# A change to a kernel

A Trainium2 kernel in raw Bass. Each change is traced through the code before it is run; then its result is given, and at the end why.

## The inputs

From the reference program:

~~~python
D_MODEL = 1024
BATCH = 1
SEQ = 256
DEPTH = 1
MIX_WIDTH = D_MODEL
HEAD_DIM = 64
ATTN_WIDTH = MIX_WIDTH // 2
N_Q_HEADS = ATTN_WIDTH // HEAD_DIM
N_KV_HEADS = 2
KV_GROUP = N_Q_HEADS // N_KV_HEADS
KV_WIDTH = N_KV_HEADS * HEAD_DIM
WINDOW = 128
ATTN_BLOCK = 128
LRU_WIDTH = MIX_WIDTH - ATTN_WIDTH
LRU_BLOCKS = 8
LRU_BLOCK_W = LRU_WIDTH // LRU_BLOCKS
CONV_WIDTH = 4
LRU_C = 8.0
IN_SPLITS = [ATTN_WIDTH, ATTN_WIDTH + KV_WIDTH, ATTN_WIDTH + 2 * KV_WIDTH, ATTN_WIDTH + 2 * KV_WIDTH + LRU_WIDTH]
IN_COLS = ATTN_WIDTH + 2 * KV_WIDTH + 2 * LRU_WIDTH
N_EXPERTS = 32
TOP_K = 4
D_EXPERT = D_MODEL
SWIGLU_LIMIT = 7.0
SWIGLU_ALPHA = 1.702
MOE_BLOCK = 256
EPS = 1e-6
DEPTH_2 = 2
GRID_W = 64
ROPE_THETA = 10000.0
Q_BLOCK = 128
MLA_HEADS = 8
MLA_Q_LORA = 256
MLA_KV_LORA = 128
MLA_NOPE = 64
MLA_ROPE = 32
MLA_V = 64
MLA_QK = MLA_NOPE + MLA_ROPE
GQA_HEADS = 8
GQA_KV_HEADS = 2
GQA_HEAD_DIM = 64
POOL_WINDOWS = (2, 4, 8, 16)
POOL_GROUPS = 4
POOL_GROUP = 128
CONV_W = 3
def setup_inputs(seed=0):
    out = dict(first_inputs(seed))
    for name, value in second_inputs(seed + 1).items():
        if name != "x":
            out[name + "_2"] = value
    return out
def setup_inputs(seed=0):
    import zlib
    import numpy as np
    out = dict(_drawn_inputs(seed))
    spreads = {}
    factors = {'b_rg_a': 8.0,
     'b_rg_x': 8.0,
     'sinks': 8.0,
     'b_router': 3.63,
     'b_gu': 6.686,
     'b_down': 8.0,
     'mla_q_norm_g_2': 6.686,
     'mla_q_head_g_2': 7.095,
     'mla_k_head_g_2': 6.75,
     'gqa_q_head_g_2': 8.0,
     'gqa_k_head_g_2': 8.0,
     'ffn_conv_b_2': 5.591}
    for name, (base, spread) in spreads.items():
        noise = np.random.default_rng([zlib.crc32(name.encode()), seed]).standard_normal(out[name].shape)
        drawn = base * np.exp(spread * noise) if base else spread * noise
        out[name] = __import__('jax').numpy.asarray(drawn.astype(out[name].dtype))
    for name, factor in factors.items():
        out[name] = (out[name] * factor).astype(out[name].dtype)
    return out
~~~

## The kernel

This version passes the check below. Parts that the changes do not touch are left out, as marked.

~~~python
from contextlib import ExitStack
import numpy as np
import concourse.bass as bass
from concourse import mybir
F32 = mybir.dt.float32
F32R = mybir.dt.float32r
I32 = mybir.dt.int32
U32 = mybir.dt.uint32
ALU = mybir.AluOpType
ACT = mybir.ActivationFunctionType
AX = mybir.AxisListType
P = 128
# ... lines 13 to 18 left out
NH = 8
# ... lines 20 to 22 left out
MQ = 96
# ... lines 24 to 62 left out
class Fills:
    def __init__(self, order, nbanks, first=0):
        self.order = [(x[0], x[1], x[2] if len(x) > 2 else first + n % nbanks) for n, x in enumerate(order)]
        self.index = {name: n for n, (name, _, _) in enumerate(self.order)}
        self.count = {"act": 0, "dve": 0}
        self.drain, self.prior, last = [], [], {}
        for n, (_, who, bank) in enumerate(self.order):
# ... lines 70 to 73 left out
    def bank(self, name):
        return self.order[self.index[name]][2]
    def full(self, name):
        return self.index[name] + 1
# ... lines 78 to 155 left out
VEC2 = {"attn_norm": 8, "q_norm": 2, "kv_norm": 1, "q_head": 1, "k_head": 1, "gq_head": 1, "gk_head": 1,
# ... lines 157 to 163 left out
def build(nc, dram, out, stop=None):
# ... lines 165 to 173 left out
    with ctx:
# ... lines 175 to 196 left out
        def v2(name, i=None):
            o, w = V2[name]
            return vec2[:, o:o + w] if i is None else vec2[:, o + i:o + i + 1]
# ... lines 200 to 228 left out
        layer = [("w_lat", 8 * 416), ("w_gq0", 8 * 256), ("w_gq1", 8 * 256), ("w_po0", 8 * 256),
                 ("w_gkv", 8 * 384), ("w_po1", 8 * 256), ("ga0", 8 * 256), ("ga1", 8 * 256), ("w_uq", 2 * 768), ("w_ukv", 1024), ("ga2", 8 * 256),
                 ("pool_w", 4 * P)] + [(f"ga{n}", 8 * 256) for n in range(3, NG - NI)] \
# ... lines 232 to 235 left out
        LAY_LAST = {"w_lat": "ckv", "w_gq0": "gq0", "w_gkv": "gk",
                    "w_uq": "uq3", "w_ukv": "uv1", "pool_w": "pl1", "up0": "up1"}
# ... lines 238 to 349 left out
        sg_full, sg_ready = signal("sg_full", R), signal("sg_ready", R)
        y_full, y_ready = signal("y_full", R), signal("y_ready", R)
        combined = signal("combined", R)
        pick_ready, pickg_ready = signal("pick_ready", 1), signal("pickg_ready", 1)
        bias_split, bias_ready, sel_ready = signal("bias_split"), signal("bias_ready"), signal("sel_ready", 1)
        e_chain = signal("expert_dve_chain", 3 * R)
        fin_chain = signal("final_dve_chain")
        x2_ready = signal("x2_ready")
        fin_full = signal("fin_full")
        xin_ready = signal("xin_ready")
        take = Carve(spare=True)
        L = {}
        tail = Carve()
        tail.areas[0][1] = HEAP - 3 * DT * T - 96
        assert tail.areas[0][1] >= SPLIT - (RING - LRING)
        take.areas[0][2] = tail.areas[0][1]
        L["sq"], L["rs"], L["mk"] = tail(NH, T), tail(NH, T), tail(NH, T)
        L["stat"], L["rq"] = tail(3, 8), tail(4, 2 * NH)
        xgain = L["mk"]
        xg2_end = SPLIT - (RING - LRING)
        xgain2 = heap[:, xg2_end - DT * T:xg2_end].rearrange("p (a b) -> p a b", a=DT)
        gu_at = V1["b_gu"][0]
        c2 = vec1[:, gu_at:gu_at + T]
        gain0 = vec1[:, gu_at + T + DT * (NL + 1):gu_at + T + DT * (NL + 2)]
        gains = vec1[:, gu_at + T:gu_at + T + DT * (NL + 1)].rearrange("p (l k) -> p l k", k=DT)
        L["cq"], L["ckv"], L["krope"] = take(2, T), take(T), take(T)
        L["gq"], L["gk"], L["gv"] = take(4, T), take(2, T), take(TT, P)
        L["pool"] = take(4, T + 2 * PAD)
        L["sumA"], L["sumB"] = take(T + 2 * PAD), take(T + 2 * PAD)
        L["mq"], L["mv"] = take(NH, T), take(TT, 512)
        L["gates"] = take(24, T)
        turned_at = [take(4, T) for _ in range(3)][0:2]
        turned_g = L["gates"][:, 20:24, :], L["gates"][:, 14:16, :]
        turned_k = L["rs"]
        rgk = L["rq"][:, 3, :].rearrange("p (a b) -> p a b", a=TT)[:, :, 0:4]
        o_hi = [h_hi[:, 0:4, :], h_hi[:, 4:8, :], f_hi[:, 4:8, :]]
        o_lo = [h_lo[:, 0:4, :], h_lo[:, 4:8, :], f_hi[:, 8:12, :]]
        merged_hi, merged_lo = f_hi[:, 12:20, :], f_lo[:, 0:8, :]
        L["p"] = L["rs"].rearrange("p a b -> p (a b)")[:, 0:3 * 512].rearrange("p (a b) -> p a b", a=3)
        L["pT"] = L["sq"].rearrange("p a b -> p (a b)").rearrange("p (a b) -> p a b", a=4)
        L["h"] = L["mq"]
        summed = L["sq"], L["mk"]
        h_full = L["mk"]
        ff_t = L["rs"][:, 4:8, :]
        conv_t = L["mk"]
        silu_t = L["sq"]
        up_t = [L["sq"][:, 4:6, :], L["sq"][:, 6:8, :]]
        heads = [f"m{h}" for h in range(NH)] + [f"g{h}" for h in range(NH)]
        order = [("ss1", "dve"), ("cq", "dve"), ("ckv", "dve"), ("gq0", "dve"), ("gq1", "dve"), ("po0", "act"),
# ... lines 399 to 407 stand in the diff
        for i in range(2 * NH + 3):
            if i < 2 * NH:
                order.append((f"s_{att[i]}", "act"))
            if 2 <= i < 2 * NH + 2:
                order.append((f"t_{att[i - 2]}", "act"))
            if i < 4:
                order.append((f"ga{i + 8}", "act"))
            if i >= 4 and i % 2 == 0:
                order.append((f"o_{att[i - 4]}", "dve"))
        order += [(f"br{2 * h + r}{b}", "dve") for h in range(2) for b in BR for r in range(2)]
        order += [(f"wo{i}", "dve") for i in range(4)] + [("ss2", "dve")]
        order += [(f"up{f}", "dve") for f in range(FT)] + [(f"dn{i}", "dve", b) for i, b in enumerate(DOWN_BANKS)]
        LF = Fills(order, 8)
        assert len({LF.bank(x) for x in ("dn0", "dn1", "dn2", "dn3", "up20", "up21")}) == 6
        assert LF.bank("ss1") != LF.bank("dn3") and LF.bank("cq") not in [LF.bank(f"dn{i}") for i in (1, 2, 3)]
        lay_full = signal("lay_full", len(order))
        lay_drained = {"act": signal("lay_drained_act", LF.count["act"]),
                       "dve": signal("lay_drained_dve", LF.count["dve"])}
        l_dchain = signal("layer_dve_chain", LCH["dve"])
        l_pchain = signal("layer_pool_chain", LCH["pool"])
        S = {name: signal(f"l_{name}", per) for name, per in {
            "vecs": 1, "sq1": 4, "var1": 1, "std1": 2, "xg": 2 * DT, "h1": 7, "lsq": 1, "lvar": 1, "lstd": 1, "lat": 1,
            "gsq": 1, "gvar": 1, "gstd": 1, "rope_g": 1, "qvar": 1, "qstd": 1,
            "ksq": 1, "kvar": 1, "kstd": 1, "rope_m": 3, "krope": 1, "mixed": 1,
            "swapped_g": 8 * 16, "swapped_q": 4 * 16, "swapped_k": 2 * 16,
            "nmax": 2 * NH, "fold": 2, "pnorm": 2 * NH, "merged": 4, "sq2": 4, "var2": 1, "std2": 1,
            "h2": 2, "vals": FT, "conv": FT, "silu": FT, "ffact": FT,
            "hfull": 2, "hhi": 16, "whi": NW + FT + 10, "wlo": NW + FT + 10, "wused": 8, "fhi": FT, "flo": FT}.items()}
        def unit(n):
            if n < FT:
                src = piece(lay_stream, f"up{n // 2}", 8, 2)[:, :, :, P * (n % 2):P * (n % 2 + 1)]
                name, src = f"up{n // 2}", src.rearrange("p k g n -> p (k g) n")
            else:
                i, c = divmod(n - FT, 3)
                name = f"down{i}{c}"
                src = piece(lay_stream, name, min(DN_K, FT - DN_K * c))
            shape = src.shape
            hi, lo = (x[:, n % 2, 0:shape[1] * shape[2]].rearrange("p (a b) -> p a b", a=shape[1]) for x in (w_hi, w_lo))
            before = n - 2
            if before < 2:
                free = (lay_full, LF.full("wo3"))
            elif before < FT:
                free = (lay_full, LF.full(f"up{before}"))
            else:
                i, c = divmod(before - FT, 3)
                free = (lay_full, LF.full(f"dn{i}")) if c == 2 else (S["wused"], 2 * i + c + 1)
            return name, src, hi, lo, free
        def early_unit(n):
            name, rows = (FIRST[n], DT) if n < NI else (f"ga{n - NI}", DT) if n < NG else (f"br{BR[(n - NG) % 3]}{(n - NG) // 3}", 4) if n < NG + NB else \
# ... lines 457 to 459 left out
        def used(name):
# ... lines 461 to 464 left out
            if name.startswith("ga"):
# ... lines 466 to 473 left out
        def partners(eng, pairs, half, first, last, done):
            for dst, src in pairs:
                for lo in range(first, last, 2 * half):
                    for a, b in ((lo, lo + half), (lo + half, lo)):
                        eng.dma_start(dst[a:a + half], src[b:b + half]).then_inc(done.sem, 16)
# ... lines 479 to 492 left out
        def _(sp):
# ... lines 494 to 573 left out
            def load_layer(l, names, before):
# ... lines 575 to 578 left out
                for name in names:
# ... lines 580 to 622 left out
                    elif name.startswith("ga"):
# ... lines 624 to 657 left out
        def _(pe):
# ... lines 659 to 1074 left out
            for l in range(NL):
                def lay(name):
                    return opened(LF, lay_drained, name, l)
                def arrived(name):
                    pe.wait_ge(*lay_in.here(name, l))
                def tiles(name, w, cols, x, nk=DT, parts=P):
                    b = halves(lay(name), parts)
# ... lines 1082 to 1085 left out
                def squares(name, ones, x, groups, parts=P):
                    b = halves(lay(name), parts)
# ... lines 1088 to 1090 left out
                def done(sig, n=1):
                    pe.wait_ge(S[sig].sem, S[sig].at(n, l))
# ... lines 1093 to 1102 left out
                def split_tile(out, w, cols, x, nk, first=False):
                    hi, lo = w
                    for k in range(nk):
                        if first and k % 4 == 0:
                            done("h1", 2 + k // 4)
# ... lines 1108 to 1112 left out
                def by_unit(name, n):
                    done("wlo", n + 1)
                    b = halves(lay(name))
# ... lines 1116 to 1118 left out
                def gates(n):
                    by_unit(f"ga{n}", NI + n)
# ... lines 1121 to 1123 left out
                ss1 = lay("ss1")
                b = halves(lay("cq"))
                for k in range(DT):
                    done("xg", k + 1)
# ... lines 1128 to 1130 left out
                    if k == DT - 3:
                        if l == 0:
                            final_squares()
                        done("sq1", 4)
                        done("fold", 1)
# ... lines 1136 to 1138 left out
                b = halves(lay("ckv"))
# ... lines 1140 to 1145 left out
                by_unit("po0", 1)
                arrived("w_gkv")
                w = piece(lay_stream, "w_gkv", 8)
                done("h1")
                b = halves(lay("gv"))
                for a in range(2):
                    last = product(b[:, a, 0:P], lambda k: L["h"][:, k, P * a:P * (a + 1)],
                                   lambda k: w[:, k, 256:384], DT)
                last.then_inc(lay_full.sem, 1)
                by_unit("gk", 2)
                by_unit("po1", 3)
                done("lsq")
                squares("sslat", const("ones"), L["sq"], [(0, 2), (2, 1)])
                done("gsq")
                def by_query(name, slots, rows, sums, n):
                    b = lay(name)
                    for t in range(TT):
                        for i in range(slots):
                            o = NH * t + n * i
                            last = mm(b[:, o:o + n], rows(i)[:, P * t:P * (t + 1)], sums, start=True, stop=True)
                    last.then_inc(lay_full.sem, 1)
                by_query("ssgq", 4, lambda i: L["sq"][:, 3 + i, :], const("pair").rearrange("p (a b) -> p a b", a=2)[:, :, 0], 2)
                by_query("ssgk", 2, lambda i: L["gates"][:, i, :], const("pair").rearrange("p (a b) -> p a b", a=2)[:, :, 0], 2)
                gates(0)
                def to_rows(bank, column, parts):
                    for a in range(2):
                        for t in range(TT):
                            last = nc.tensor.transpose(bank[0:parts, T * a + P * t:T * a + P * (t + 1)],
                                                       column(a, t).to_broadcast([P, parts]), ident)
                    last.then_inc(lay_full.sem, 1)
                done("gstd")
                to_rows(lay("rgk"), lambda a, t: L["rq"][:, 3, NH * t + 2 * a:NH * t + 2 * a + 1], P)
                gates(1)
                done("lat")
                arrived("w_uq")
                w = piece(lay_stream, "w_uq", 2)
                for i in range(4):
                    tiles(f"uq{i}", w, 2 * MQ * i, lambda k: L["cq"][:, k, :], 2, MQ)
                arrived("w_ukv")
                w = piece(lay_stream, "w_ukv", 8)
                for i in range(4):
                    b = halves(lay(f"uk{i}"))
                    for a in range(2):
                        last = mm(b[0:HD, a, :], w[:, 2 * i + a, 0:HD], L["ckv"], start=True, stop=True)
                    last.then_inc(lay_full.sem, 1)
                for t in range(TT):
                    b = lay(f"uv{t}")
                    mm(b[:, :].rearrange("p (a b) -> p a b", a=NH), L["ckv"][:, P * t:P * (t + 1)], w[:, :, HD:P],
# ... lines 1194 to 1205 stand in the diff
                for i in range(2):
                    b = halves(lay(f"pl{i}"))
                    for a in range(2):
# ... lines 1209 to 1215 stand in the diff
                    if i < 2 * NH:
                        if i == 0:
                            done("rope_g")
                        if i == NH:
                            done("rope_m", 3)
                        name = att[i]
                        n = int(name[1])
                        b = halves(lay(f"s_{name}"))
                        if name[0] == "m":
                            q, k = L["mq"][0:MQ, n, :], L["mk"][0:MQ, n, :]
                        else:
                            r = slice(HD * (n % 2), HD * (n % 2) + HD)
                            q, k = L["gq"][r, n // 2, :], L["gk"][r, n // 4, :]
                        for a in range(2):
                            last = mm(b[:, a, :], q[:, P * a:P * (a + 1)], k, start=True, stop=True)
                        last.then_inc(lay_full.sem, 1)
                    if 2 <= i < 2 * NH + 2:
                        done("pnorm", i - 1)
                        b = lay(f"t_{att[i - 2]}")
                        pr = L["p"][:, (i - 2) % 3, :].rearrange("p (a b) -> p a b", a=2)
                        for st in range(2):
                            for a in range(2):
                                last = nc.tensor.transpose(b[:, T * st + P * a:T * st + P * (a + 1)],
                                                           pr[:, a, P * st:P * (st + 1)], ident)
                        last.then_inc(lay_full.sem, 1)
                    if i < 4:
                        gates(i + 8)
                    if i == 2 * NH:
                        pe.wait_ge(lay_drained["dve"].sem, lay_drained["dve"].at(LF.drain[LF.index["pl1"]][1], l))
                        done("wlo", NG + 1)
                        pooled = [None, None]
                    if 2 * NH <= i < 2 * NH + 2:
                        r = i - 2 * NH
                        pooled[r] = halves(lay(f"br{r}{BR[0]}"))
                        for a in range(2):
                            split_steps(pooled[r][:, a, :], early_unit(NG)[2:], 2 * P * r + P * a, (o_hi[2], o_lo[2]),
                                        range(3 if a else 4), 4)
                    if i >= 4 and i % 2 == 0:
                        b = lay(f"o_{att[i - 4]}")
                        for g in (i - 4, i - 3):
                            drained_act(f"t_{att[g]}")
                            n = int(att[g][1])
                            r = slice(HD * (n % 2), HD * (n % 2) + HD)
                            for st in range(2):
                                v = L["mv"][:, st, HD * n:HD * (n + 1)] if att[g][0] == "m" else \
                                    L["gv"][:, st, HD * (n // 4):HD * (n // 4 + 1)]
                                last = mm(b[r, 0:T], v, L["pT"][:, g % 4, T * st:T * (st + 1)],
                                          start=st == 0, stop=st == 1)
# ... lines 1264 to 1267 left out
                for n in range(1, NB):
                    done("wlo", NG + n + 1)
# ... lines 1270 to 1273 left out
                    for r in range(2):
                        b = halves(lay(f"br{2 * (n // 3) + r}{br}"))
# ... lines 1276 to 1278 left out
                for i in range(4):
                    done("wlo", NG + NB + i + 1)
                    b = halves(lay(f"wo{i}"))
                    _, _, hi, lo = early_unit(NG + NB + i)
                    for k in range(DT):
                        if i == 0 and k % 2 == 0:
                            done("h1", 3 + k // 2 + 1)
# ... lines 1286 to 1292 left out
                def plain(b, f, ks):
                    w = piece(lay_stream, "up0", 8, 2)
                    for k in ks:
                        if f == 0:
                            done("xg", DT + k + 1)
# ... lines 1298 to 1301 left out
                ss2 = lay("ss2")
                b = halves(lay("up0"))
                plain(b, 0, range(4))
                done("fold", 2)
                mm(ss2[:, 0:T], const("ones"), L["sq"][:, 0, :], start=True, stop=False)
                done("sq2", 4)
# ... lines 1308 to 1311 left out
                plain(halves(lay("up1")), 1, range(DT)).then_inc(lay_full.sem, 1)
                for f in range(2, FT):
                    done("wlo", NW + f - 1)
                    _, _, hi, lo, _ = unit(f)
                    b = halves(lay(f"up{f}"))
                    for g in range(2):
                        for k in range(DT):
                            if f == 2 and g == 0 and k % 4 == 0:
                                done("h2", k // 4 + 1)
# ... lines 1321 to 1325 left out
                for i in range(4):
                    b = halves(lay(f"dn{i}"))
                    for c in range(3):
                        if i == 0:
                            done("flo", min(DN_K * (c + 1), FT))
                        done("wlo", NW + FT + 3 * i + c - 1)
# ... lines 1332 to 1342 left out
        def _(act):
            f = nc.scalar.activation
            def full(name):
                act.wait_ge(mix_full.sem, MIXFILLS.full(name))
                return psum[MIXFILLS.bank(name)]
# ... lines 1348 to 1508 left out
            for l in range(NL):
                def full(name):
                    act.wait_ge(lay_full.sem, lay_full.at(LF.full(name), l))
                    return psum[LF.bank(name)]
# ... lines 1513 to 1520 left out
                def two(b):
                    return b.rearrange("p (a b) -> p a b", a=2)
# ... lines 1523 to 1526 left out
                def gates(n):
                    o = 8 * (n % 3) + 2 * (n // 3)
                    out_of(f"ga{n}", L["gates"][:, o:o + 2, :], func=ACT.Tanh, scale=0.5)
                    lead(NI + n + 2)
                def out_dve(name):
                    act.wait_ge(lay_drained["dve"].sem, lay_drained["dve"].at(LF.drain[LF.index[name]][1], l))
                ready("vecs")
                lead(0)
                f(L["rs"][:, 1, :], c2, ACT.Sqrt).then_inc(S["std1"].sem, 1)
                ready("var1")
                f(L["rs"][:, 0, :], L["rs"][:, 0, :], ACT.Sqrt).then_inc(S["std1"].sem, 1)
                lead(1)
                out_dve("ckv")
                f(L["sq"][:, 0:2, :], L["cq"], ACT.Square)
                f(L["sq"][:, 2, :], L["ckv"], ACT.Square).then_inc(S["lsq"].sem, 1)
                ready("h1")
                for i in range(2):
                    f(h_hi[:, 4 * i:4 * i + 4, :], L["h"][:, 4 * i:4 * i + 4, :], ACT.Copy).then_inc(S["hhi"].sem, 1)
                full("gq1")
                lead(2)
                out_of("po0", L["pool"][:, 0:2, PAD:PAD + T])
                lead(3)
                out_of("gv", L["gv"], lambda b: two(b)[:, :, 0:P])
                full("gk")
                lead(4)
                out_dve("gk")
                f(L["sq"][:, 3:7, :], L["gq"], ACT.Square)
                f(L["gates"][:, 0:2, :], L["gk"], ACT.Square).then_inc(S["gsq"].sem, 1)
                out_of("po1", L["pool"][:, 2:4, PAD:PAD + T])
                lead(5)
                ready("lvar")
                f(L["rs"][:, 0:2, :], L["rs"][:, 0:2, :], ACT.Sqrt).then_inc(S["lstd"].sem, 1)
                ready("gvar")
                f(L["rq"][:, 1, :], L["rq"][:, 1, :], ACT.Sqrt, scale=1.0 / HD)
                f(rgk, rgk, ACT.Sqrt).then_inc(S["gstd"].sem, 1)
                gates(0)
                gates(1)
                for i in range(4):
                    b = two(full(f"uq{i}"))[0:MQ]
                    f(L["mq"][0:MQ, 2 * i:2 * i + 2, :], b, ACT.Identity, scale=v2("q_head", 0)[0:MQ])
                    f(L["sq"][0:MQ, 2 * i:2 * i + 2, :], b, ACT.Square).then_inc(lay_drained["act"].sem, 1)
                own("uq3")
                partners(act, [(turned_at[n], L["mq"][:, 4 * n:4 * n + 4, :]) for n in range(2)], 16, 64, MQ, S["swapped_q"])
                for i in range(4):
                    out_of(f"uk{i}", L["mk"][0:HD, 2 * i:2 * i + 2, :], lambda b: two(b)[0:HD])
                f(L["mk"][64:96, :, :], L["krope"][64:96, :].unsqueeze(1).to_broadcast([32, NH, T]), ACT.Copy) \
                    .then_inc(S["krope"].sem, 1)
                for t in range(TT):
                    out_of(f"uv{t}", L["mv"][:, t, :], lambda b: b)
                full("ssq")
                ready("krope")
                own("uk3")
# ... lines 1579 to 1589 stand in the diff
                gates(6)
                out_dve("rk3")
                partners(act, [(turned_k, L["mk"])], 16, 64, MQ, S["swapped_k"])
                gates(7)
                for i in range(2 * NH + 3):
                    if i < 2 * NH:
                        b = two(full(f"s_{att[i]}"))
                        ready("nmax", i + 1)
                        scale = two(L["rq"][:, 0 if att[i][0] == "m" else 1, :])[:, :, int(att[i][1])]
                        st = L["stat"][:, i % 3, :]
                        pr = two(L["p"][:, i % 3, :])
                        f(pr[:, 0, :], b[:, 0, :], ACT.Exp, scale=scale[:, 0:1], bias=st[:, 2:3], accum_out=st[:, 4:5])
                        f(pr[:, 1, :], b[:, 1, :], ACT.Exp, scale=scale[:, 1:2], bias=st[:, 3:4], accum_out=st[:, 5:6]) \
                            .then_inc(lay_drained["act"].sem, 1)
                    if 2 <= i < 2 * NH + 2:
                        out_of(f"t_{att[i - 2]}", L["pT"][:, (i - 2) % 4, :], lambda b: b)
                    if i < 4:
                        gates(i + 8)
                    if i >= 4 and i % 2 == 0:
                        n = int(att[i - 4][1])
                        f(o_hi[0 if att[i - 4][0] == "m" else 1][:, n // 2, :], full(f"o_{att[i - 4]}")[:, 0:T], ACT.Copy) \
                            .then_inc(S["hhi"].sem, 1)
                def merged_lead(h):
                    for i in (2 * h, 2 * h + 1):
                        ready("merged", i + 1)
                        f(merged_hi[:, 2 * i:2 * i + 2, :], summed[h][:, 4 * (i % 2):4 * (i % 2) + 2, :], ACT.Copy) \
                            .then_inc(S["hhi"].sem, 1)
                for n in range(NB):
                    full(f"br{2 * (n // 3) + 1}{BR[n % 3]}")
                    if n == NB - 1:
                        merged_lead(1)
                    lead(NG + n + 2)
                    if n == 2:
                        merged_lead(0)
                for i in range(4):
                    if i < 2:
                        full(f"wo{i}")
                        lead(NG + NB + i + 2)
                    act.wait_ge(lay_drained["dve"].sem, lay_drained["dve"].at(LF.drain[LF.index[f"wo{i}"]][1], l))
                    f(L["sq"][:, 2 * i:2 * i + 2, :], xT[:, 2 * i:2 * i + 2, :], ACT.Square).then_inc(S["sq2"].sem, 1)
                def leading(n):
                    name, src, hi, _, free = unit(n)
                    act.wait_ge(*lay_in.here(name, l))
                    act.wait_ge(free[0].sem, free[0].at(free[1], l))
                    f(hi, src, ACT.Copy).then_inc(S["whi"].sem, 1)
                leading(2)
                ready("var2")
                f(L["rs"][:, 0, :], L["rs"][:, 0, :], ACT.Sqrt).then_inc(S["std2"].sem, 1)
# ... lines 1638 to 1642 left out
                for ft in range(FT + 2):
                    if ft < FT:
# ... lines 1645 to 1647 left out
                        else:
                            leading(ft + 2)
                            b = two(full(f"up{ft}"))
                        if ft >= 4:
                            ready("ffact", ft - 3)
                        for g in range(2):
                            c = g * FT + ft
                            ins = f(conv_t[:, 2 * (ft % 4) + g, :], b[:, g, :], ACT.Identity,
                                    scale=v2("conv_w", 2 * FT + c), bias=v2("conv_b", c))
# ... lines 1657 to 1673 left out
        def _(dve):
# ... lines 1675 to 1677 left out
            def full(name):
                dve.wait_ge(mix_full.sem, MIXFILLS.full(name))
                return psum[MIXFILLS.bank(name)]
            def taken(ins):
                ins.then_inc(mix_drained["dve"].sem, 1)
            def own(name):
                dve.wait_ge(mix_drained["dve"].sem, MIXFILLS.drain[MIXFILLS.index[name]][1])
            def variance(name, dst, n, ready):
                taken(v.tensor_scalar(dst, full(name)[:, 0:T], 1.0 / n, EPS, ALU.mult, ALU.add))
# ... lines 1687 to 1710 left out
            def modulation(r):
                b = full(f"at{r}").rearrange("p (b g n) -> p g b n", b=4, g=4)[:, :, :, 0]
                taken(v.tensor_tensor(modT[:, 16 * r:16 * r + 16].rearrange("p (g b) -> p g b", g=4), b,
# ... lines 1714 to 1726 left out
            for i in range(2):
                dve.wait_ge(conv_base.sem, i + 1)
                for j in range(3):
                    for t in (2 * i, 2 * i + 1):
                        ins = v.scalar_tensor_tensor(out=xc[:, t, :], in0=xr[:, t, j:j + T], scalar=v1("conv_w", 4 * t + j),
# ... lines 1732 to 1761 left out
            def masked(half):
                hs = slice(4 * half, 4 * half + 4)
                for h in range(4 * half, 4 * half + 4):
                    b = full(f"s{h}")
                    taken(v.scalar_tensor_tensor(out=probs[:, h, :], in0=b[:, 0:384], scalar=HD ** -0.5, in1=const("band"),
# ... lines 1767 to 1786 left out
            for t in range(4):
                ins = v.scalar_tensor_tensor(out=merged[:, 4 + t, :], in0=lru_a[:, t, :], scalar=v1("g_lru", t),
# ... lines 1789 to 1796 left out
            for t in range(4):
                ins = v.scalar_tensor_tensor(out=merged[:, t, :], in0=attnT[:, t, :], scalar=v1("g_attn", t),
# ... lines 1799 to 1805 left out
            def added(i):
                b = full(f"mo{i}")
                for a in range(2):
                    k = 2 * i + a
                    ins = v.scalar_tensor_tensor(out=xT[:, k, :], in0=b[:, T * a:T * (a + 1)],
                                                 scalar=modT[:, 16 + k:17 + k], in1=xT[:, k, :],
                                                 op0=ALU.mult, op1=ALU.add)
                    if a:
                        taken(ins)
# ... lines 1815 to 1835 left out
            taken(v.tensor_tensor(lg, b[:, 0:2 * NE].rearrange("p (a b) -> p a b", a=2),
# ... lines 1837 to 1852 left out
            taken(v.tensor_copy(counts_i[0:1, 0:NE], b[0:1, 64:96]))
# ... lines 1854 to 1968 left out
            for l in range(NL):
                c = Chain(dve, l_dchain, l)
                def full(name):
                    dve.wait_ge(lay_full.sem, lay_full.at(LF.full(name), l))
                    return psum[LF.bank(name)]
                def taken(ins):
                    ins.then_inc(lay_drained["dve"].sem, 1)
# ... lines 1976 to 1981 left out
                def two(b):
                    return b.rearrange("p (a b) -> p a b", a=2)
                def mean(dst, src, n):
                    return v.tensor_scalar(dst, src, 1.0 / n, EPS, ALU.mult, ALU.add)
                def scaled(dst, g, r, **kw):
                    return v.scalar_tensor_tensor(out=dst, in0=dst, scalar=g, in1=r, op0=ALU.mult, op1=ALU.mult)
                v.tensor_copy(vec2[:, :], vec2_all[:, bass.ds(l, 1), :].rearrange("p a b -> p (a b)")) \
                    .then_inc(S["vecs"].sem, 1)
                def rest_early(n):
                    _, src, hi, lo = early_unit(n)
                    ready("whi", n + 1)
                    v.tensor_tensor(lo, src, hi.bitcast(F32), ALU.subtract).then_inc(S["wlo"].sem, 1)
                ready("vecs")
                r1 = L["rs"][:, 0, :]
                taken(v.scalar_tensor_tensor(out=r1, in0=full("ss1")[:, 0:T], scalar=1.0 / D, in1=c2, op0=ALU.mult,
# ... lines 1997 to 2002 left out
                c.mark(v.memset(c2, 1.0))
                def by_token(dst, src):
                    n = dst.shape[1]
                    r = L["rs"][0:dst.shape[0], 0, :].unsqueeze(1).to_broadcast([dst.shape[0], n, T])
                    return v.tensor_tensor(dst, src, r, ALU.mult)
                if l == 0:
                    dve.wait_ge(xin_ready.sem, DT)
                taken(by_token(L["cq"], two(full("cq"))))
                b = two(full("ckv"))
                c.mark(by_token(L["ckv"].unsqueeze(1), b[:, 0:1, :]))
                taken(v.tensor_tensor(L["krope"][64:96, :], b[64:96, 1, :], L["rs"][64:96, 0, :], ALU.mult))
                v.tensor_tensor(L["h"], xgain, r1.unsqueeze(1).to_broadcast([P, DT, T]), ALU.mult).then_inc(S["h1"].sem, 1)
                rest_early(0)
                ready("h1")
                for i in range(2):
                    ready("hhi", i + 1)
                    v.tensor_tensor(h_lo[:, 4 * i:4 * i + 4, :], L["h"][:, 4 * i:4 * i + 4, :],
                                    h_hi[:, 4 * i:4 * i + 4, :].bitcast(F32), ALU.subtract).then_inc(S["h1"].sem, 1)
                rest_early(1)
                c.mark(v.tensor_tensor(xT[:, :, :], xT[:, :, :], L["rs"][:, 1, :].unsqueeze(1).to_broadcast([P, DT, T]),
                                       ALU.mult))
                taken(by_token(L["gq"][:, 0:2, :], two(full("gq0"))))
                taken(v.tensor_copy(L["gq"][:, 2:4, :], two(full("gq1"))))
                rest_early(2)
                rest_early(3)
                taken(v.tensor_copy(L["gk"], two(full("gk"))))
                own("gk")
                c.settle()
                rest_early(4)
                b = two(full("sslat"))
                c.mark(mean(L["rs"][:, 0, :], b[:, 0, :], 256))
                taken(mean(L["rs"][:, 1, :], b[:, 1, :], 128))
                own("sslat")
                v.reciprocal(L["rs"][:, 0:2, :], L["rs"][:, 0:2, :]).then_inc(S["lvar"].sem, 1)
                rest_early(5)
                ready("lstd")
                for k in range(2):
                    c.mark(scaled(L["cq"][:, k, :], v2("q_norm", k), L["rs"][:, 0, :]))
                scaled(L["ckv"], v2("kv_norm", 0), L["rs"][:, 1, :]).then_inc(S["lat"].sem, 1)
                rq = L["rq"]
                taken(mean(rq[:, 1, :], full("ssgq")[:, 0:2 * NH], HD))
                taken(mean(rgk, full("ssgk")[:, 0:2 * NH].rearrange("p (a b) -> p a b", a=TT)[:, :, 0:4], HD))
                own("ssgk")
                c.mark(v.reciprocal(rq[:, 1, :], rq[:, 1, :]))
                v.reciprocal(rgk, rgk).then_inc(S["gvar"].sem, 1)
                ready("gsq")
                c.mark(v.tensor_scalar(L["gq"], L["gq"], v2("gq_head", 0), None, ALU.mult))
                taken(scaled(L["gk"], v2("gk_head", 0), two(full("rgk"))))
                rest_early(6)
# ... lines 2052 to 2061 stand in the diff
                    taken(scaled(k, v2("k_head", 0)[0:MQ], two(full(f"rk{i}"))[0:MQ]))
                rest_early(9)
                rest_early(10)
                rot = slice(HD, MQ)
                mq, mk = L["mq"][rot], L["mk"][rot]
                def by_angle(table, x):
                    n = x.shape[1]
                    c.mark(v.tensor_tensor(x, x, table.unsqueeze(1).to_broadcast([x.shape[0], n, T]), ALU.mult))
                for i in range(2):
                    b = full(f"pl{i}")
                    for k in (2 * i, 2 * i + 1):
                        c.mark(v.tensor_scalar(o_hi[2][:, k, :], b[:, T * (k % 2):T * (k % 2 + 1)], v2("pool_scale", k), None,
                                               ALU.mult))
                c.settle()
                for i in range(2):
                    b = full(f"pl{i}")
                    for k in (2 * i, 2 * i + 1):
                        ins = v.scalar_tensor_tensor(out=o_lo[2][:, k, :], in0=b[:, T * (k % 2):T * (k % 2 + 1)],
                                                     scalar=v2("pool_scale", k), in1=o_hi[2][:, k, :].bitcast(F32),
                                                     op0=ALU.mult, op1=ALU.subtract)
                        if k % 2:
                            taken(ins)
                        else:
                            c.mark(ins)
                ready("swapped_g", 8 * 16)
                for table, x in (("sin_g", turned_g[0]), ("sin_g", turned_g[1]), ("cos_g", L["gq"]), ("cos_g", L["gk"])):
                    by_angle(const(table), x)
                rest_early(11)
                c.settle()
                own("pl1")
                c.mark(v.tensor_tensor(L["gq"], L["gq"], turned_g[0], ALU.add))
                v.tensor_tensor(L["gk"], L["gk"], turned_g[1], ALU.add).then_inc(S["rope_g"].sem, 1)
                rest_early(12)
                ready("swapped_k", 2 * 16)
                by_angle(const("sin_m")[rot], turned_k[rot])
                by_angle(const("cos_m")[rot], mk)
                c.settle()
                v.tensor_tensor(mk, mk, turned_k[rot], ALU.add).then_inc(S["rope_m"].sem, 1)
                ready("rope_m", 1)
                ready("qstd")
                for i in range(2 * NH + 4):
                    if i < 2 * NH:
                        b = full(f"s_{att[i]}")
                        scale = two(rq[:, 0 if att[i][0] == "m" else 1, :])[:, :, int(att[i][1])]
                        st = L["stat"][:, i % 3, :]
                        c.step(v.tensor_reduce(st[:, 0:2], two(b), AX.X, ALU.max))
                        v.scalar_tensor_tensor(out=st[:, 2:4], in0=st[:, 0:2], scalar=-1.0, in1=scale, op0=ALU.mult,
                                               op1=ALU.mult).then_inc(S["nmax"].sem, 1)
                    if 1 <= i <= 2 * NH:
                        out_act(f"s_{att[i - 1]}")
                        st = L["stat"][:, (i - 1) % 3, :]
                        c.step(v.reciprocal(st[:, 6:8], st[:, 4:6]))
                        pr = two(L["p"][:, (i - 1) % 3, :])
                        v.tensor_tensor(pr, pr, st[:, 6:8].unsqueeze(2).to_broadcast([P, 2, T]), ALU.mult) \
                            .then_inc(S["pnorm"].sem, 1)
                    if i < 4 or i == 2 * NH + 1:
                        rest_early(13 + min(i, 4))
                    if i >= 5 and i % 2:
                        name = att[i - 5]
                        br, k = 0 if name[0] == "m" else 1, int(name[1]) // 2
                        b = full(f"o_{name}")
                        ready("hhi", 2 + (i - 3) // 2)
                        taken(v.tensor_tensor(o_lo[br][:, k, :], b[:, 0:T], o_hi[br][:, k, :].bitcast(F32), ALU.subtract))
                    if i == 0:
                        ready("swapped_q", 4 * 16)
                        by_angle(const("cos_m")[rot], mq)
                        for n in range(2):
                            by_angle(const("sin_m")[rot], turned_at[n][rot])
                    elif i == 1:
                        for n in range(2):
                            part = mq[:, 4 * n:4 * n + 4, :]
                            v.tensor_tensor(part, part, turned_at[n][rot], ALU.add).then_inc(S["rope_m"].sem, 1)
                    elif i == 2:
                        ready("rope_m", 3)
                out_act("ga11")
                for h in range(2):
                    for j, br in enumerate(BR):
                        for i in (2 * h, 2 * h + 1):
                            o = 4 * (i % 2)
                            acc, tmp = summed[h][:, o:o + 2, :], summed[h][:, o + 2:o + 4, :]
                            g = L["gates"][:, 8 * br + 2 * i:8 * br + 2 * i + 2, :]
                            taken(v.scalar_tensor_tensor(out=tmp if j else acc, in0=g, scalar=1.0, in1=two(full(f"br{i}{br}")),
# ... lines 2144 to 2155 left out
                        rest_early(NG + 3 * h + j + 2)
                c.settle()
                for i in range(4):
                    taken(v.scalar_tensor_tensor(out=xT[:, 2 * i:2 * i + 2, :], in0=two(full(f"wo{i}")), scalar=0.5,
                                                 in1=xT[:, 2 * i:2 * i + 2, :], op0=ALU.mult, op1=ALU.add))
                    own(f"wo{i}")
                    for k in (2 * i, 2 * i + 1):
                        v.tensor_scalar(xgain2[:, k, :], xT[:, k, :], v2("ffn_norm", k), None, ALU.mult).then_inc(S["xg"].sem, 1)
                    if i < 2:
                        rest_early(NG + NB + i + 2)
# ... lines 2166 to 2170 left out
                taken(mean(r1, full("ss2")[:, 0:T], D))
# ... lines 2172 to 2183 left out
                for ft in range(FT + 2):
                    if ft < FT:
                        if ft < 2:
                            taken(by_token(up_t[ft], two(full(f"up{ft}"))))
                            b = up_t[ft]
                            own(f"up{ft}")
                        else:
                            rest(ft + 2)
                            b = two(full(f"up{ft}"))
                        ready("vals", ft + 1)
                        for tap in (0, 2):
                            for g in range(2):
                                dst = conv_t[:, 2 * (ft % 4) + g, :]
                                to, src = (slice(1, T), slice(0, T - 1)) if tap == 0 else (slice(0, T - 1), slice(1, T))
                                ins = v.scalar_tensor_tensor(out=dst[:, to], in0=b[:, g, src],
                                                             scalar=v2("conv_w", 2 * FT * tap + g * FT + ft),
                                                             in1=dst[:, to], op0=ALU.mult, op1=ALU.add)
                                if ft >= 2 and tap == 2 and g == 1:
                                    taken(ins)
# ... lines 2203 to 2222 left out
                def added(i):
                    taken(v.tensor_tensor(xT[:, 2 * i:2 * i + 2, :], two(full(f"dn{i}")), xT[:, 2 * i:2 * i + 2, :],
# ... lines 2225 to 2237 left out
        def _(pool):
# ... lines 2239 to 2242 left out
            for l in range(NL):
# ... lines 2244 to 2265 left out
                for i, w in enumerate(POOLS):
# ... lines 2267 to 2278 left out
                    ins = g.tensor_tensor(x[:, PAD:PAD + T], dst[:, 0:T], x[:, PAD:PAD + T], ALU.subtract)
# ... lines 2280 to 2288 left out
def kernel(**inputs):
# ... lines 2290 to 2306 left out
    for l in range(NL):
        y = {k: v[l] for k, v in x.items() if k.endswith("_2")}
        two = {
            "attn_norm": tiled(y["attn_norm_g_2"]), "q_norm": tiled(y["mla_q_norm_g_2"]),
            "kv_norm": tiled(y["mla_kv_norm_g_2"]), "q_head": rows(y["mla_q_head_g_2"], 1),
            "k_head": rows(y["mla_k_head_g_2"], 1), "gq_head": rows(y["gqa_q_head_g_2"], 2),
# ... lines 2313 to 2316 left out
        layers.append(np.concatenate([two[k] for k in VEC2], 1))
# ... lines 2318 to 2337 left out
~~~

## The check

Each version is built for the chip and then run in the instruction-level simulator with its race detector on. The run must end, and the outputs must be finite and agree with the reference within bounds. A version can fail by a data race, a semaphore race, a deadlock, NaN or inf, wrong values, a read of memory that it has not written, or a refusal by the build. The simulator fills memory that was never written with NaN and refuses most reads of bytes that still belong to an earlier tile.

## Change 1, to the kernel above

~~~diff
--- before.py
+++ after.py
@@ -399,9 +399,9 @@
                  ("gv", "act"), ("gk", "dve"), ("po1", "act"), ("sslat", "dve"), ("ssgq", "dve"),
                  ("ssgk", "dve"), ("ga0", "act"), ("rgk", "dve"), ("ga1", "act")]
         order += [(f"uq{i}", "act") for i in range(4)] + [(f"uk{i}", "act") for i in range(4)]
-        order += [("uv0", "act"), ("uv1", "act"), ("ssq", "dve"), ("ssk", "dve"), ("ga2", "act")]
-        order += [(f"rk{i}", "dve") for i in range(4)]
-        order += [("pl0", "dve"), ("pl1", "dve")] + [(f"ga{n}", "act") for n in range(3, 7)]
+        order += [("uv0", "act"), ("uv1", "act"), ("ssq", "dve"), ("ga2", "act"), ("ssk", "dve")]
+        order += [("pl0", "dve"), ("pl1", "dve"), ("ga3", "act")] + [(f"rk{i}", "dve") for i in range(4)]
+        order += [(f"ga{n}", "act") for n in range(4, 7)]
         order += [("ga7", "act")]
         att = heads[NH:] + heads[:NH]
         DOWN_BANKS = (2, 3, 4, 5)
@@ -1194,12 +1194,9 @@
                        start=True, stop=True).then_inc(lay_full.sem, 1)
                 drained_act("uq3")
                 by_query("ssq", NH, lambda i: L["sq"][0:MQ, i, :], const("ones", 1)[0:MQ, :], 1)
+                gates(2)
                 done("ksq")
                 by_query("ssk", NH, lambda i: L["sq"][0:MQ, i, :], const("ones", 1)[0:MQ, :], 1)
-                gates(2)
-                done("kstd")
-                for i in range(4):
-                    to_rows(lay(f"rk{i}"), lambda a, t: L["rq"][:, 2, NH * t + 2 * i + a:NH * t + 2 * i + a + 1], MQ)
                 arrived("pool_w")
                 done("mixed")
                 w = piece(lay_stream, "pool_w", 4)
@@ -1209,7 +1206,11 @@
                         last = mm(b[:, a, :], w[:, 2 * i + a, :], L["pool"][:, 2 * i + a, PAD:PAD + T],
                                   start=True, stop=True)
                     last.then_inc(lay_full.sem, 1)
-                for n in range(3, 7):
+                gates(3)
+                done("kstd")
+                for i in range(4):
+                    to_rows(lay(f"rk{i}"), lambda a, t: L["rq"][:, 2, NH * t + 2 * i + a:NH * t + 2 * i + a + 1], MQ)
+                for n in range(4, 7):
                     gates(n)
                 gates(7)
                 for i in range(2 * NH + 3):
@@ -1579,11 +1580,11 @@
                 f(L["sq"][0:MQ], L["mk"][0:MQ], ACT.Square).then_inc(S["ksq"].sem, 1)
                 out_dve("rgk")
                 partners(act, ((turned_g[0], L["gq"]), (turned_g[1], L["gk"])), HD // 2, 0, P, S["swapped_g"])
+                gates(2)
                 ready("qvar")
                 f(L["rq"][:, 0, :], L["rq"][:, 0, :], ACT.Sqrt, scale=1.0 / MQ).then_inc(S["qstd"].sem, 1)
                 ready("kvar")
                 f(L["rq"][:, 2, :], L["rq"][:, 2, :], ACT.Sqrt).then_inc(S["kstd"].sem, 1)
-                gates(2)
                 gates(3)
                 gates(4)
                 gates(5)
@@ -2052,10 +2053,10 @@
                 taken(mean(rq[:, 0, :], full("ssq")[:, 0:2 * NH], MQ))
                 own("ssq")
                 v.reciprocal(rq[:, 0, :], rq[:, 0, :]).then_inc(S["qvar"].sem, 1)
+                rest_early(7)
                 taken(mean(rq[:, 2, :], full("ssk")[:, 0:2 * NH], MQ))
                 own("ssk")
                 v.reciprocal(rq[:, 2, :], rq[:, 2, :]).then_inc(S["kvar"].sem, 1)
-                rest_early(7)
                 rest_early(8)
                 for i in range(4):
                     k = L["mk"][0:MQ, 2 * i:2 * i + 2, :]
~~~

### Trace

1. The diff, hunk by hunk.
   - Fill order: `ssk` moves after `ga2`; `pl0`, `pl1`, `ga3` move ahead of `rk0..rk3`. This touches PSUM banks, `lay_full` and the DVE `lay_drained` numbering.
   - PE: `gates(2)` moves between `ssq` and `ssk`; the `kstd` wait and the `rk` fills go after the pool products and `gates(3)`; the gate loop starts at 4.
   - ACT: `gates(2)` moves ahead of `qvar` and `kvar`.
   - DVE: `rest_early(7)` moves from after `kvar` to before the `ssk` read. The `rk` loop and `pl` loops stay.

2. Fill indices. `ss1` to `po0` are 0 to 5, then `gv` 6, `gk` 7, `po1` 8, `sslat` 9, `ssgq` 10, `ssgk` 11, `ga0` 12, `rgk` 13, `ga1` 14, `uq` 15-18, `uk` 19-22, `uv` 23-24. New: `ssq` 25, `ga2` 26, `ssk` 27, `pl0` 28, `pl1` 29, `ga3` 30, `rk0..rk3` 31-34, `ga4` 35, `ga5` 36, `ga6` 37, `ga7` 38. The PE emits in exactly this order, so `lay_full` is numbered correctly. The length is unchanged, so later banks and the bank asserts are as before.

3. Does the early `gates(2)` form a cycle? PE `by_unit("ga2", NI + 2)` waits `wlo` NI+3. With `by_unit("po1", 3)` before `gates(0)`, NI is 4, so it needs `rest_early(6)`, which DVE issues before `ssq`. Bank 2 was `uq3`'s; ACT drains that before this point. ACT `gates(2)` then needs `ga2` full. This closes.

4. Does `ga3` on PE wait on something behind `kstd`? It is unit 7, so it needs `wlo` 8 from `rest_early(7)`, now before DVE reads `ssk`. That needs `whi` 8 from `lead(7)` in ACT `gates(1)`, which is earlier. PE reaches `ssk` without needing unit 7. ACT takes `kvar` before its `gates(3)`, and `kstd` frees the PE for `rk0`. The pool products wait on `mixed`, whose producer lines are left out. No cycle shows.

5. Do the drains happen in the numbered order on ACT? ACT drains `uv0`, `uv1`, `ga2`, `ga3`, `ga4`: same as the list. Closed.

6. And on DVE? The printed use `LF.drain[LF.index["pl1"]][1]` as a count on `lay_drained["dve"]` makes the drain number a position among DVE fills in list order. Counting: `ss1` 1, `cq` 2, `ckv` 3, `gq0` 4, `gq1` 5, `gk` 6, `sslat` 7, `ssgq` 8, `ssgk` 9, `rgk` 10, `ssq` 11, `ssk` 12. New: `pl0` 13, `pl1` 14, `rk0..rk3` 15-18. The DVE code still runs `taken(scaled(k, ..., two(full(f"rk{i}"))[0:MQ]))` four times first, then `rest_early(9)`, `rest_early(10)`, and only then the `pl` loops with `taken(ins)`. So increments 13 to 16 come from `rk0..rk3`, and 17 and 18 from `pl0` and `pl1`. The numbers and the drains disagree.

7. Who relies on 13 and 14? Index 36 mod 8 is bank 4, last held by `pl0` (28); index 37 is bank 5, last held by `pl1` (29). `lay("ga5")` therefore waits for DVE count 13, met once `rk0` is drained; `lay("ga6")` waits for 14, met by `rk1`.

8. Does another wait hold `ga5` back? It is unit 9, so `done("wlo", 10)` requires `rest_early(9)`, which precedes every `pl` read. `ga6` needs `wlo` 11 from `rest_early(10)`, also before them. `ga7`, unit 11, needs `rest_early(11)`, after them, too late. `ga4` at 35 reuses `ssk`'s bank, count 12, correctly numbered. Nothing printed orders `ga5`'s matmuls after `v.tensor_scalar(o_hi[2][:, k, :], b[:, T * (k % 2):...]` on bank 4.

9. Timing at that point: after `rest_early(9)` DVE waits in `rest_early(10)` for `whi` 11, from ACT `gates(4)`'s `lead(10)` behind `ga4`. PE finishes `ga4` and may go straight into `ga5`. So PE can write bank 4 before or during DVE's reads of `pl0`; the pool result would be overwritten by gate sums. The PSUM page of the Trainium skill also makes a simultaneous TensorE write and VectorE read of one bank and quadrant a collision.

10. Remaining users. ACT `out_dve("rk3")` now waits 18, which needs the `pl` drains; those need only `lead(10)`, issued in `gates(4)` before it, so there is no hang and the wait is merely stronger. DVE `own("pl1")` waits 14, weaker than meant, but `c.settle()` stands before it. PE's `pl1` wait at `i == 2 * NH` is weaker too: 14 no longer covers the `o_lo[2]` writes. Though `done("wlo", NG + 1)` follows, DVE issues `rest_early(16)` and `rest_early(17)` after them.

11. Weighing. The build has no new operand or shape, and no cycle was found. The fault is the DVE drain numbering: `ga5` is released by `rk0`'s increment and overwrites `pl0`'s bank with its reads unordered, and `ga6` does the same to `pl1`. A race detector should report this before the wrong pooled values reach the output comparison. The forecast is a data race on PSUM.

Verdict before the run: it fails with a data race (chance of passing: 3 in 100).

### Result

The version failed with a data race.

~~~text
PsumBankConflict: PSUM bank conflict (core 0): DVE READ(bank4) and the earlier PE WRITE(bank4) both use PSUM bank 4, partitions 0-31, and nothing orders them: the earlier instruction is PE instruction #3743 and engine DVE is only synchronized with PE instructions through #3701.
Prior Instruction I-2919 :  PE Matmult out=[dt.float32@bank4_set+256:[[512, 128], [1, 256]]] in=[dt.float32r@h_hi_set+1280:[[2048, 128], [1, 256]], dt.float32r@w_lo_set+3456:[[4096, 128], [1, 128]]] start_tensor_calc=False stop_tensor_calc=False tile_size=(128, 128) tile_position=(0, 0) 
Current Instruction I-11413 : DVE TensorScalarPtr wait:S[lay_full]>=29 out=[dt.float32r@f_hi_set+1024:[[5632, 128], [1, 256]]] in=[dt.float32@bank4_set:[[512, 128], [1, 256]], dt.float32@vec2_set+15:[[203, 128], [1, 1]]] op0=AluOpType.mult reverse0=False op1=AluOpType.bypass reverse1=False apply_transpose=False is_tensor_scalar_addr=False is_scalar_tensor_tensor=False is_tensor_tensor_scan=False negate_second_output=False  update:S[layer_dve_chain]++1
~~~

## Trying a fix

Steps 6 to 9 found this. DVE I-11413 waits `S[lay_full]>=29`, the fill of `pl0`, and reads bank 4; the earlier PE #3743 is `ga5`'s matmul there, released by `rk0`'s drain at count 13. A repair must drain `pl0`, `pl1` before `rk0..rk3` on DVE, and `own("pl1")` must again cover `rk3`.

~~~diff
--- before.py
+++ after.py
@@ -2059,9 +2059,4 @@
                 v.reciprocal(rq[:, 2, :], rq[:, 2, :]).then_inc(S["kvar"].sem, 1)
                 rest_early(8)
-                for i in range(4):
-                    k = L["mk"][0:MQ, 2 * i:2 * i + 2, :]
-                    taken(scaled(k, v2("k_head", 0)[0:MQ], two(full(f"rk{i}"))[0:MQ]))
-                rest_early(9)
-                rest_early(10)
                 rot = slice(HD, MQ)
                 mq, mk = L["mq"][rot], L["mk"][rot]
@@ -2085,4 +2080,9 @@
                         else:
                             c.mark(ins)
+                for i in range(4):
+                    k = L["mk"][0:MQ, 2 * i:2 * i + 2, :]
+                    taken(scaled(k, v2("k_head", 0)[0:MQ], two(full(f"rk{i}"))[0:MQ]))
+                rest_early(9)
+                rest_early(10)
                 ready("swapped_g", 8 * 16)
                 for table, x in (("sin_g", turned_g[0]), ("sin_g", turned_g[1]), ("cos_g", L["gq"]), ("cos_g", L["gk"])):
@@ -2090,5 +2090,5 @@
                 rest_early(11)
                 c.settle()
-                own("pl1")
+                own("rk3")
                 c.mark(v.tensor_tensor(L["gq"], L["gq"], turned_g[0], ALU.add))
                 v.tensor_tensor(L["gk"], L["gk"], turned_g[1], ALU.add).then_inc(S["rope_g"].sem, 1)
~~~

DVE increments 13 and 14 now come from `pl0` and `pl1`, and 15 to 18 from `rk0..rk3`, so `ga5` and `ga6` wait for the pool reads. The pool fills need no `rk` drain, and `rest_early(9)` and `rest_early(10)` still follow `lead(9)` and `lead(10)` without a cycle. The chain keeps its number of marks. The remaining risk is an ordering in left-out lines, such as an earlier user of `f_hi`; it looks small. Chance of passing: 88 in 100.

The patched version passed the check.

The pass bears out that draining `pl0` and `pl1` before `rk0..rk3` on DVE, as the new list has them, removes the conflict; the patched version was not run on a chip. "A repair must drain" them in that order is too strong: it is one cure, and it fits only while the list and the PE keep the pool fills ahead of `rk0..rk3`. The patch cures the fault and keeps pool products first, but DVE's `rk` reads, `rest_early(9)` and `rest_early(10)` now wait behind them. "`own("pl1")` must again cover `rk3`" is too strong: `out_dve("rk3")` precedes the `swapped_k` copies, which DVE awaits before touching `mk`. That hunk was not tested alone.

## Why change 1 failed

A drain number is a fill's position among its own engine's fills in `order`, so a wait for it is met by whichever `taken` calls come first, and it covers the intended read only if that read's own `taken` call is among them. The body of `Fills` is partly left out; the printed uses of `LF.drain` and the run bear this reading out. Before the change both had `rk` ahead of `pl`: `ga5`'s bank was last held by `rk0`, and count 13 was truly its drain.

A chip could be harmed: the PSUM page of the Trainium skill says that a TensorE write against a VectorE read of one bank and quadrant raises `PSUM_COLLISION` and mostly returns wrong data. Even without overlap in time, `ga5` could replace the pool product before it is read.

The trace in hindsight. The forecast was right. Steps 6 to 8 decided it and hold: drain numbers against DVE's issue order, then the bank shared by `pl0` and `ga5`, then the `wlo` wait that does not help. Steps 3, 4 and 7 rest in part on left-out bodies of `opened`, `used`, `lead` and `Fills`, and step 4 leaves the producer of `mixed` open; the pass of the patched version shows that these waits close there. The message settles the `pl0`/`ga5` pair. The `ga6`/`pl1` twin and the weaker `pl1` wait at `i == 2 * NH` were not shown to fail by themselves; the patched version has neither, since its pool drains are 13 and 14.

To carry over. When fills are reordered in a list that turns positions into drain counts, compare the order of the `taken` calls on each draining engine with the list, and check which later fill each early increment releases.
